# A change to a kernel

A Trainium2 kernel in raw Bass. Each change is traced through the code before it is run; then its result is given, and at the end why.

## The inputs

From the reference program:

~~~python
D_MODEL = 1024
BATCH = 1
SEQ = 256
DEPTH = 2
PLE_DIM = 256
D_FF = 2816
LN_EPS = 1e-5
DEEPNORM_ALPHA = (2 * DEPTH) ** 0.25
DEEPNORM_BETA = (8 * DEPTH) ** -0.25
MACARON_W = 0.5
RW_HEADS = 8
RW_HEAD = 64
RW_WIDTH = RW_HEADS * RW_HEAD
RW_DECAY_LORA = 64
RW_AAA_LORA = 64
RW_GATE_LORA = 160
RW_GN_EPS = 1e-5 * RW_HEAD
GLA_HEADS = 4
GLA_DK = 64
GLA_DV = 128
GLA_GATE_LORA = 16
GLA_GATE_NORM = 16.0
GLA_CHUNK = 64
GDN_HEADS = 4
GDN_DK = 128
GDN_DV = 128
GDN_CONV = 4
GDN_CHUNK = 64
HEAD_NORM_EPS = 1e-6
L2_EPS = 1e-6
N_BRANCH = 3
BRANCH_WIDTH = 512
RW_SPLITS = (RW_WIDTH, RW_WIDTH, RW_WIDTH, RW_DECAY_LORA, RW_AAA_LORA, RW_GATE_LORA)
GLA_SPLITS = (GLA_HEADS * GLA_DK, GLA_HEADS * GLA_DK, GLA_HEADS * GLA_DV, GLA_GATE_LORA, GLA_HEADS * GLA_DV)
GDN_QKV = GDN_HEADS * (2 * GDN_DK + GDN_DV)
GDN_SPLITS = (GDN_QKV, GDN_HEADS, GDN_HEADS, GDN_HEADS * GDN_DV)
RW_IN = sum(RW_SPLITS)
D_IN = sum(GROUP_SPLITS)
GRID_W = 64
CTX_LEN = 256
N_MIXERS = 2
def setup_inputs(seed=0):
    out = dict(first_inputs(seed))
    for name, value in second_inputs(seed + 1).items():
        if name != "x":
            out[name + "_2"] = value
    return out
def setup_inputs(seed=0):
    import zlib
    import numpy as np
    out = dict(_drawn_inputs(seed))
    spreads = {}
    factors = {'rw_w2': 8.0,
     'rw_a0': 8.0,
     'rw_a2': 3.638,
     'rw_k_k': 8.0,
     'rw_k_a': 8.0,
     'rw_r_k': 3.361,
     'rw_gn_g': 8.0,
     'rw_gn_b': 8.0,
     'gla_gk_w2': 8.0,
     'gla_norm_g': 8.0,
     'gdn_a_log': 3.57,
     'gdn_norm_g': 8.0,
     'ctx_2': 2.802,
     'norm_mix_w_2': 3.761,
     'attn_q_norm_2': 8.0,
     'attn_k_norm_2': 8.0,
     'hgrn_out_norm_2': 6.819,
     'norm_ffn_w_2': 3.311}
    for name, (base, spread) in spreads.items():
        noise = np.random.default_rng([zlib.crc32(name.encode()), seed]).standard_normal(out[name].shape)
        drawn = base * np.exp(spread * noise) if base else spread * noise
        out[name] = jnp.asarray(drawn.astype(out[name].dtype))
    for name, factor in factors.items():
        out[name] = (out[name] * factor).astype(out[name].dtype)
    return out
~~~

## The kernel

This version passes the check below. Parts that the changes do not touch are left out, as marked.

~~~python
from contextlib import ExitStack
import numpy as np
import concourse.bass as bass
from concourse import mybir
F32 = mybir.dt.float32
U32 = mybir.dt.uint32
ACT = mybir.ActivationFunctionType
ALU = mybir.AluOpType
AX = mybir.AxisListType
P = 128
D = 1024
KT = D // P
SEQ = 256
CTX = 256
DEPTH = 2
D_FF = 2816
FT = D_FF // P
# ... lines 18 to 21 left out
RING = 3
# ... lines 23 to 31 left out
        self.wait_ge, self.sem_inc = eng.wait_ge, eng.sem_inc
    def up(self, sem, n=1):
        self.raised[sem.name] = self.raised.get(sem.name, 0) + n
        return n
    def sent(self, sem):
        return self.raised[sem.name]
    def due(self, sem, n=1):
        self.seen[sem.name] = self.seen.get(sem.name, 0) + n
        return self.seen[sem.name]
class Banks:
    def __init__(self, banks, filled, freed):
        self.banks, self.filled, self.freed = banks, filled, freed
        self.opened = self.taken = 0
    def next_free(self):
        return self.opened + 1
    def free_bank(self):
        self.opened += 1
        return self.banks[(self.opened - 1) % len(self.banks)]
    def next_filled(self):
        return self.taken + 1
    def filled_bank(self):
        self.taken += 1
        return self.banks[(self.taken - 1) % len(self.banks)]
def constants():
    p, f = np.arange(P)[:, None], np.arange(P)[None, :]
    same = p // C == f // C
    parts = {"ident": p == f, "ones": np.ones((P, P)), "half_ones": same,
# ... lines 59 to 65 left out
    tok = np.arange(SEQ)
    pos = np.stack([tok // GRID_W, tok % GRID_W], 1).astype(np.float32)
    freq = np.float32(ROPE_THETA) ** (-(np.arange(AXIS_DIM // 2, dtype=np.float32) * np.float32(2.0) / np.float32(AXIS_DIM)))
# ... lines 69 to 75 stand in the diff
        cols.append(m.astype(np.float32))
        n += m.shape[1]
    at["causal2"] = (at["strictU"][0], 2 * P)
# ... lines 79 to 81 left out
def two_blocks(nc, a, out):
    ctx = ExitStack()
    with ctx:
        def sb(name, shape, dt=F32):
            return ctx.enter_context(nc.sbuf_tensor(name, shape, dt))
        def sem(name):
            return ctx.enter_context(nc.semaphore(name))
# ... lines 89 to 94 left out
        ada_ready = sem("ada_ready")
# ... lines 96 to 104 left out
        cols_free = sem("cols_free")
# ... lines 106 to 112 left out
        ctx_landed = sem("ctx_landed")
        ddecay_ready = sem("ddecay_ready")
        decay_ready = sem("decay_ready")
        diag_ready = sem("diag_ready")
# ... lines 117 to 123 left out
        dve_step = sem("dve_step")
# ... lines 125 to 143 left out
        lb_exp_ready = sem("lb_exp_ready")
        lb_max_ready = sem("lb_max_ready")
        lb_rows_landed = sem("lb_rows_landed")
# ... lines 147 to 202 left out
        xT_ready = sem("xT_ready")
        x_landed = sem("x_landed")
# ... lines 205 to 210 stand in the diff
        to_dve = Banks(psum[:4], dve_bank_filled, dve_bank_freed)
        to_act = Banks(psum[4:], act_bank_filled, act_bank_freed)
        ring = sb("ring", [P, RING, 8, 512])
        xtok = sb("xtok", [P, 2, D])
        ctok = sb("ctok", [P, 2, D])
        xT = sb("xT", [P, KT, 512])
        lnp = sb("lnp", [P, 2, D])
        cst = sb("cst", [P, CST_COLS])
        def const(name):
            off, n = CST_AT[name]
            return cst[:, off:off + n]
        ident, ones, half_ones, head_sel = const("ident"), const("ones"), const("half_ones"), const("head_sel")
# ... lines 223 to 225 left out
        rows = sb("rows", [P, P])
# ... lines 227 to 229 left out
        gnp = sb("gnp", [P, 2, 512])
# ... lines 231 to 237 stand in the diff
        arena_cols = (nc.sbuf_bytes_remaining - 64) // 4
        arena_cols -= arena_cols % 16
        arena = sb("arena", [P, arena_cols])
        def at(off, *shape):
            n = int(np.prod(shape))
            assert off + n <= arena_cols, (off, shape, arena_cols)
            v = arena[:, off:off + n]
            if len(shape) == 2:
                v = v.rearrange("p (a b) -> p a b", a=shape[0])
            if len(shape) == 3:
                v = v.rearrange("p (a b c) -> p a b c", a=shape[0], b=shape[1])
            if len(shape) == 4:
                v = v.rearrange("p (a b c d) -> p a b c d", a=shape[0], b=shape[1], c=shape[2])
            return v
        hid = arena[:, 0:FT * 512]
        silu_buf = at(FT * 512, 2, 512)
        block = ctx.enter_context(nc.Block())
# ... lines 255 to 273 left out
            def ffn(w_gate, g0, w_up, u0, w_down, modulation=None, marks=()):
                for b in range(FT // 2):
                    if b in marks:
                        modulation(1)
                    load((0, 0, k_rows(w_gate, g0 + 256 * b, 256)), (0, 256, k_rows(w_up, u0 + 256 * b, 256)))
                for half in range(2):
                    for k0 in range(0, FT, 8):
                        load((0, 0, k_rows(w_down, 512 * half, 512)[:, k0:min(k0 + 8, FT)]))
# ... lines 282 to 291 left out
        def first_loads(load, wide, ffn):
            ada = iter([(n // 12, n % 12 * 512) for n in range(DEPTH * 6 * D // 512)])
            def modulation(n):
                for _ in range(n):
# ... lines 296 to 303 stand in the diff
                wide(W[l], GLA0 + 1040, 512)
# ... lines 305 to 307 left out
                for n in range(3):
# ... lines 309 to 320 stand in the diff
                self.blocks = self.ada = 0
                self.to_release = 0
                self.landed = {}
            def mm(self, o, lhsT, rhs, start=True, stop=True):
                return self.e.matmul(o, lhsT, rhs, start=start, stop=stop, skip_group_check=True)
            def turn(self, o, x, n=P):
                return self.e.transpose(o, x, ident[0:n, 0:n])
            def release(self, mm):
                if self.to_release:
                    self.to_release -= 1
                    mm.then_inc(block_used, 1)
            def block(self, parts=1):
                n = self.blocks % RING
                self.landed[n] = self.landed.get(n, 0) + 16 * parts
                self.wait_ge(block_landed[n], self.landed[n])
                self.blocks += 1
                return ring[:, n]
            def used(self):
                self.to_release += 1
        def pe_program(eng):
            pe = Tensor(eng)
            pe.sem_inc(block_used, pe.up(block_used, RING))
# ... lines 343 to 359 stand in the diff
            for g in range(0, len(widths), per):
                pe.wait_ge(banks.freed, banks.next_free())
                bank = banks.free_bank()
                mine = widths[g:g + per]
                for j, w in enumerate(mine):
                    for k in range(KT):
# ... lines 366 to 369 left out
                        if j == len(mine) - 1 and k == KT - 1:
                            mm.then_inc(banks.filled, 1)
                    c0 += w
        def pe_tok(pe, blk, banks, c0, w, lhs, tts=(0, 1), K=KT, start=True, last=True, opened=None):
            if opened is None:
                opened = []
                for _ in tts:
                    pe.wait_ge(banks.freed, banks.next_free())
                    opened.append(banks.free_bank())
            for tt, bank in zip(tts, opened):
                for k in range(K):
                    mm = pe.mm(bank[:, 0:w], lhs(k, tt), blk[:, k, c0:c0 + w], start and k == 0, last and k == K - 1)
                    if k == 0:
                        pe.release(mm)
                    if last and k == K - 1:
                        mm.then_inc(banks.filled, 1)
            return opened
        def x_lhs(k, tt):
# ... lines 388 to 394 stand in the diff
                between(b)
                blk = pe.block(2)
                if T == SEQ:
                    pe_T(pe, blk, to_act, 0, [P, P], T)
                    pe_T(pe, blk, to_dve, 256, [P, P], T)
                else:
                    for j in range(2):
# ... lines 402 to 409 stand in the diff
                    blk = pe.block()
                    lhs = hid_lhs(T)
                    opened = pe_tok(pe, blk, to_dve, 0, 512, lambda k, tt: lhs(k0 + k, tt), tts, n, k0 == 0,
                                    k0 + n == FT, opened)
                    pe.used()
        def act_turn_x(act, tts):
# ... lines 416 to 424 left out
            act.sem_inc(xT_ready, act.up(xT_ready))
        def act_ffn(act, T, between=None):
            for g in range(FT * T // 512):
                if between:
                    between(g)
                act.wait_ge(to_act.filled, to_act.next_filled())
                bank = to_act.filled_bank()
                act.wait_ge(silu_used, act.due(silu_used))
                ins = act.e.activation(silu_buf[:, act.silus % 2], bank[:], ACT.Silu)
                ins.then_inc(to_act.freed, act.up(to_act.freed))
                act.wait_ge(to_act.freed, act.sent(to_act.freed))
                act.sem_inc(silu_ready, act.up(silu_ready))
                act.silus += 1
        def dve_ffn(dve, T, gate_rows=None):
# ... lines 439 to 452 left out
        def dve_residual_norm(dve, scale, gated=None):
# ... lines 454 to 487 left out
        def dve_ln_rows(dve, gain):
            v = nc.vector
            for tt in range(2):
# ... lines 491 to 496 left out
                ins = v.scalar_tensor_tensor(out=x, in0=lnp[:, 1], scalar=gain, in1=x, op0=ALU.mult, op1=ALU.add)
# ... lines 498 to 506 stand in the diff
                dve.wait_ge(x_turned, dve.due(x_turned))
# ... lines 508 to 510 left out
        def act_std(act, n=2):
            for _ in range(n):
                act.wait_ge(var_ready, act.due(var_ready))
                act.e.activation(small[:, 3:4], small[:, 2:3], ACT.Sqrt).then_inc(std_ready, act.up(std_ready))
                act.wait_ge(std_ready, act.sent(std_ready))
        def act_prepare_sqrt(act):
# ... lines 517 to 558 stand in the diff
# ... lines 559 to 1278 left out
        def act_levels(act, F, scale, forward=True, late_unit=None):
# ... lines 1280 to 1887 left out
        def dve_ple(dve):
            v = nc.vector
            def gated(half, tt, x):
                dve.wait_ge(ple_ready, dve.due(ple_ready))
                ins = v.tensor_tensor(p_gate[:, half, tt], p_gate[:, half, tt], p_proj[:, half, tt], ALU.mult)
                ins.then_inc(dve_step, dve.up(dve_step))
                dve.wait_ge(dve_step, dve.sent(dve_step))
                v.tensor_tensor(x, x, p_gate[:, half, tt], ALU.add).then_inc(dve_step, dve.up(dve_step))
                dve.wait_ge(dve_step, dve.sent(dve_step))
            return gated
        HID = FT * 512 + 1024
        xn = at(HID, 2, 2, D)
        MIX_W, FFN_W, ADA_B = 0, 16, 32
        mod = modp[:, 0:DEPTH * 96].rearrange("p (l a s) -> p l a s", l=DEPTH, s=2)
        Amod = modp[:, 208:272].rearrange("p (l w k s) -> p l w k s", l=DEPTH, w=2, k=KT)
        lbc = modp[:, 272:304]
        lb, omlb = lbc[:, 0:8], lbc[:, 8:16]
# ... lines 1905 to 1947 stand in the diff
        def act_ada_turn(act):
# ... lines 1949 to 1955 stand in the diff
# ... lines 1956 to 1986 left out
        def pe_norm_mod(pe, streams):
            for s in streams:
                pe.wait_ge(xn_ready, pe.due(xn_ready))
                for q in range(4):
                    pe.wait_ge(to_act.freed, to_act.next_free())
                    bank = to_act.free_bank()
                    for j in range(2):
                        for tt in range(2):
                            kt = 2 * q + j
                            o = j * SEQ + tt * P
                            mm = pe.turn(bank[:, o:o + P], xn[:, s, tt, kt * P:(kt + 1) * P])
                            if j and tt:
                                mm.then_inc(to_act.filled, 1)
        def act_norm_mod(act, l, which, streams):
            act_prepare_sqrt(act)
            for s in streams:
                for tt in range(2):
# ... lines 2004 to 2009 stand in the diff
                    bank = to_act.filled_bank()
                    for j in range(2):
                        kt = 2 * q + j
# ... lines 2013 to 2021 left out
            act.sem_inc(xT_ready, act.up(xT_ready))
# ... lines 2023 to 2043 left out
        def dve_norm_mod(dve, streams):
            for s in streams:
                for tt in range(2):
                    for half in range(2):
                        dve_half_stats(dve, stream_tok[s][:, tt, 512 * half:512 * half + 512], 2 * s + tt, half)
# ... lines 2049 to 2075 stand in the diff
                c_ = slice(half * 512, (half + 1) * 512)
                for s in streams:
                    for tt in range(2):
# ... lines 2079 to 2086 left out
                        dve_half_stats(dve, x, 2 * s + tt, half)
# ... lines 2088 to 2094 stand in the diff
        qk_tok = t(4, QKH * 64)
        av_tok = t(4, 256)
        kz = t(8, P)
# ... lines 2098 to 2101 left out
        asq = at(t.o, QKH * 64)
# ... lines 2103 to 2126 stand in the diff
                            o = (4 * q + k) * P
                            mm = pe.turn(bank[:, k * P:(k + 1) * P], src[:, o:o + P])
# ... lines 2129 to 2195 left out
        def attention_units():
# ... lines 2197 to 2204 stand in the diff
                        ins = e.copy(qk_tok[:, tt, half * 512:(half + 1) * 512], bank[:])
# ... lines 2206 to 2209 left out
                    e.copy(qk_tok[:, tt, 1024:1280], bank[:, 0:256]).then_inc(act_step, act.up(act_step))
                    act.wait_ge(act_step, act.sent(act_step))
# ... lines 2212 to 2228 stand in the diff
            act.sem_inc(qkT_ready, act.up(qkT_ready))
# ... lines 2230 to 2271 left out
        def dve_attention(dve):
            v = nc.vector
            v.memset(kz[:], 0.0).then_inc(dve_step, dve.up(dve_step))
# ... lines 2275 to 2281 stand in the diff
                v.tensor_tensor(sq3, x, x, ALU.mult).then_inc(dve_step, dve.up(dve_step))
# ... lines 2283 to 2300 left out
                if tt < 2:
# ... lines 2302 to 2318 left out
                    v.tensor_tensor(x1, tmp(0), tmp(1), ALU.subtract).then_inc(dve_step, dve.up(dve_step))
# ... lines 2320 to 2326 stand in the diff
                    ins = v.tensor_copy(kzv[:, :, par, 64 * par:64 * par + 64], x[:, 16:20])
# ... lines 2328 to 2332 left out
            banks = list(score_banks)
# ... lines 2334 to 2392 left out
        hQ = u(KT * SEQ)
# ... lines 2394 to 2398 left out
        hk = [[ctok[:].rearrange("p a b -> p (a b)").rearrange("p (k t) -> p k t", k=KT),
               hgate.rearrange("p a b -> p (a b)").rearrange("p (k t) -> p k t", k=KT)],
# ... lines 2401 to 2407 stand in the diff
            return x.rearrange("p k t -> p (k t)")
        def pe_hgrn(pe):
            pe.wait_ge(xT_ready, pe.due(xT_ready))
# ... lines 2411 to 2595 left out
        def dve_hgrn(dve):
# ... lines 2597 to 2713 left out
            for tt in range(2):
# ... lines 2715 to 2717 left out
                v.tensor_tensor(y, y, lnp[:, 1], ALU.mult).then_inc(dve_step, dve.up(dve_step))
# ... lines 2719 to 2723 left out
        def second_loads(load, wide, ffn):
# ... lines 2725 to 2728 left out
            for c0 in (2 * D, 4 * D, 0, 3 * D, D):
# ... lines 2730 to 2736 stand in the diff
            mm = pe.turn(bank[:, 0:P], rows[:])
            mm.then_inc(to_dve.filled, 1)
# ... lines 2739 to 2747 stand in the diff
            pe_norm_mod(pe, (0, 1))
            pe_hgrn(pe)
# ... lines 2750 to 2760 stand in the diff
            act_norm_mod(act, 1, 0, (0, 1))
# ... lines 2762 to 2766 left out
        def dve_parameters(dve):
            v = nc.vector
            dve.wait_ge(to_dve.filled, to_dve.next_filled())
# ... lines 2770 to 2776 stand in the diff
                v.tensor_tensor(mod[:, l], mod[:, l], b, ALU.add).then_inc(dve_step, dve.up(dve_step))
# ... lines 2778 to 2786 left out
            v.tensor_copy(lbc[:, 0:16], bank[:, 0:16]).then_inc(to_dve.freed, dve.up(to_dve.freed))
            dve.wait_ge(to_dve.freed, dve.sent(to_dve.freed))
            m_ = lbc[:, 16:24]
            v.tensor_tensor(m_, lbc[:, 0:8], lbc[:, 8:16], ALU.max).then_inc(dve_step, dve.up(dve_step))
            dve.wait_ge(dve_step, dve.sent(dve_step))
            v.tensor_tensor(lbc[:, 0:8], lbc[:, 0:8], m_, ALU.subtract).then_inc(dve_step, dve.up(dve_step))
            dve.wait_ge(dve_step, dve.sent(dve_step))
            ins = v.tensor_tensor(lbc[:, 8:16], lbc[:, 8:16], m_, ALU.subtract)
            ins.then_inc(lb_max_ready, dve.up(lb_max_ready))
            dve.wait_ge(lb_max_ready, dve.sent(lb_max_ready))
            dve.wait_ge(lb_exp_ready, dve.due(lb_exp_ready))
            v.tensor_tensor(m_, lbc[:, 0:8], lbc[:, 8:16], ALU.add).then_inc(dve_step, dve.up(dve_step))
# ... lines 2799 to 2801 left out
            v.tensor_tensor(lbc[:, 24:32], lbc[:, 0:8], m_, ALU.mult).then_inc(dve_step, dve.up(dve_step))
            dve.wait_ge(dve_step, dve.sent(dve_step))
            v.tensor_tensor(lbc[:, 16:24], lbc[:, 8:16], m_, ALU.mult).then_inc(dve_step, dve.up(dve_step))
# ... lines 2805 to 2808 left out
            v.tensor_tensor(lb, lbc[:, 16:24], lbc[:, 24:32], ALU.subtract).then_inc(dve_step, dve.up(dve_step))
            dve.wait_ge(dve_step, dve.sent(dve_step))
            v.tensor_scalar(omlb, lb, -1.0, 1.0, ALU.mult, ALU.add).then_inc(dve_step, dve.up(dve_step))
# ... lines 2812 to 2820 stand in the diff
# ... lines 2821 to 2825 left out
            for tt in range(2):
                dve_rstd(dve, tt)
                ins = v.scalar_tensor_tensor(out=xtok[:, tt], in0=xtok[:, tt], scalar=small[:, 4:5], in1=lnp[:, 1],
# ... lines 2829 to 2835 stand in the diff
            e.dma_start(rows[16:32, :], a["norm_ffn_w_2"].rearrange("l (r p) -> (l r) p", p=P)).then_inc(rows2_landed, 16)
# ... lines 2837 to 2847 stand in the diff
            e.dma_start(cst[:, LVL0:LVL0 + 3 * P], a["cst"][:, LVL0:LVL0 + 3 * P]).then_inc(lvl_landed, 16)
            pool.wait_ge(lnp_free, pool.due(lnp_free))
            e.dma_start(lnp[:, 1], a["hgrn_out_norm_2"][0:1, :].broadcast_to([P, D])).then_inc(out_norm_landed, 16)
            pool.wait_ge(out_norm_used, pool.due(out_norm_used))
            e.dma_start(lnp[:, 1], a["final_norm_w_2"].rearrange("(a n) -> a n", a=1).broadcast_to([P, D])
# ... lines 2853 to 2896 stand in the diff
            dve.sem_inc(x_ready, dve.up(x_ready))
# ... lines 2898 to 2909 stand in the diff
            def ln(l, n):
                for j, w in enumerate((a["ln_g"], a["ln_b"])):
                    e.dma_start(lnp[:, j], w[l, n:n + 1, :].broadcast_to([P, D])).then_inc(ln_landed, 16)
            for l in range(DEPTH):
# ... lines 2914 to 2917 left out
                for n in range(1, 4):
                    if n > 1:
# ... lines 2920 to 2925 stand in the diff
            sp_program(eng)
        @block.tensor
        def _(eng):
            pe_program(eng)
        @block.scalar
        def _(eng):
# ... lines 2932 to 2970 left out
~~~

## The check

Each version is built for the chip and then run in the instruction-level simulator with its race detector on. The run must end, and the outputs must be finite and agree with the reference within bounds. A version can fail by a data race, a semaphore race, a deadlock, NaN or inf, wrong values, a read of memory that it has not written, or a refusal by the build. The simulator fills memory that was never written with NaN and refuses most reads of bytes that still belong to an earlier tile.

## Change 1, to the kernel above

~~~diff
--- before.py
+++ after.py
@@ -69,7 +69,6 @@
     ang = (pos[:, :, None] * freq).astype(np.float32)
     table = np.stack([np.cos(ang), np.sin(ang)], 1).reshape(SEQ // P, P, 2 * AXIS_DIM)
     parts["rope"] = table.transpose(1, 0, 2).reshape(P, -1)
-    parts["pair_sel"] = p % 32 == np.arange(2)[None, :]
     at, cols, n = {}, [], 0
     for name, m in parts.items():
         at[name] = (n, m.shape[1])
@@ -205,6 +204,7 @@
         x_ready = sem("x_ready")
         x_rows_ready = sem("x_rows_ready")
         x_turned = sem("x_turned")
+        xT_dve_ready = sem("xT_dve_ready")
         xn_ready = sem("xn_ready")
         block_landed = [sem(f"block_landed{i}") for i in range(RING)]
         psum = [ctx.enter_context(nc.psum_tensor(f"bank{i}", [P, 512], F32)) for i in range(8)]
@@ -231,7 +231,7 @@
         normg = sb("normg", [P, 2, P])
         ab_par = sb("ab_par", [P, 2, 4])
         modp = sb("modp", [P, 304])
-        rope, pair_sel = const("rope"), const("pair_sel")
+        rope = const("rope")
         LVL0 = CST_AT["lvl"][0]
         ln_cols = cst[:, LVL0:LVL0 + P]
         c_wide = cst[:, LVL0 + P:LVL0 + 3 * P].rearrange("p (k m) -> p k m", k=KT)
@@ -296,8 +296,8 @@
                     l2, c0 = next(ada)
                     wide(a["ada_w_2"][l2], c0, 512)
             for l in range(DEPTH):
-                ffn(a["ffn_w1"][l, 0], 0, a["ffn_w3"][l, 0], 0, a["ffn_w2"][l, 0], modulation, IN_FFN[0])
-                modulation(IN_TRANSITION[0])
+                ffn(a["ffn_w1"][l, 0], 0, a["ffn_w3"][l, 0], 0, a["ffn_w2"][l, 0], modulation, IN_FFN)
+                modulation(IN_TRANSITION[l][0])
                 wide(W[l], 1536, 288)
                 wide(W[l], 0, 1536)
                 wide(W[l], GLA0, 1024)
@@ -309,12 +309,12 @@
                     wide(W[l], GATE0 + 1024 * n, 1024)
                     load((None, 0, k_rows(a["w_branch"][l, n], 0, 1024)))
                 wide(a["w_o"][l], 0, 1024)
-                modulation(IN_TRANSITION[1])
-                ffn(a["ffn_w1"][l, 1], 0, a["ffn_w3"][l, 1], 0, a["ffn_w2"][l, 1], modulation, IN_FFN[1])
-                modulation(IN_TRANSITION[2])
+                modulation(IN_TRANSITION[l][1])
+                ffn(a["ffn_w1"][l, 1], 0, a["ffn_w3"][l, 1], 0, a["ffn_w2"][l, 1], modulation, IN_FFN)
+                modulation(IN_TRANSITION[l][2])
                 load((None, 0, k_rows(a["ple_w_proj"][l], 0, 1024)))
                 wide(a["ple_w_gate"][l], 0, 1024)
-                modulation(IN_TRANSITION[3])
+                modulation(IN_TRANSITION[l][3])
         class Tensor(Side):
             def __init__(self, eng):
                 super().__init__(eng)
@@ -343,17 +343,17 @@
             pe.wait_ge(consts_landed, pe.due(consts_landed, 16))
             first_pe(pe)
             second_pe(pe)
-        def pe_turn_x(pe, tts):
+        def pe_turn_x(pe, tts, banks):
             for tt, src in tts:
                 pe.wait_ge(x_ready, pe.due(x_ready))
                 for q in range(2):
-                    pe.wait_ge(to_act.freed, to_act.next_free())
-                    bank = to_act.free_bank()
+                    pe.wait_ge(banks[q].freed, banks[q].next_free())
+                    bank = banks[q].free_bank()
                     for k in range(4):
                         kt = 4 * q + k
                         mm = pe.turn(bank[:, k * P:(k + 1) * P], src[:, kt * P:(kt + 1) * P])
                         if k == 3:
-                            mm.then_inc(to_act.filled, 1)
+                            mm.then_inc(banks[q].filled, 1)
         def pe_T(pe, blk, banks, c0, widths, T=SEQ, x=None):
             x = xT if x is None else x
             per = 512 // T
@@ -388,7 +388,7 @@
             return xT[:, k, tt * P:(tt + 1) * P]
         def hid_lhs(T):
             return lambda k, tt: hid[:, k * T + tt * P:k * T + (tt + 1) * P]
-        def pe_ffn(pe, T, between):
+        def pe_ffn(pe, T, between, before_down=None, between_halves=None):
             tts = tuple(range(T // P))
             pe.wait_ge(xT_ready, pe.due(xT_ready))
             for b in range(FT // 2):
@@ -402,8 +402,12 @@
                         pe_T(pe, blk, to_act, j * P, [P], T)
                         pe_T(pe, blk, to_dve, 256 + j * P, [P], T)
                 pe.used()
+            if before_down:
+                before_down()
             pe.wait_ge(hidden_ready, pe.due(hidden_ready))
             for half in range(2):
+                if half and between_halves:
+                    between_halves()
                 opened = None
                 for k0 in range(0, FT, 8):
                     n = min(8, FT - k0)
@@ -498,9 +502,12 @@
                 ins.then_inc(dve_step, dve.up(dve_step))
                 dve.wait_ge(dve_step, dve.sent(dve_step))
             dve.sem_inc(ln_used, dve.up(ln_used))
-        def dve_layer_norm(dve, scale, gated=None, last=False):
+        def dve_layer_norm(dve, l, n, scale, gated=None):
+            last = (l, n) == (DEPTH - 1, 3)
             dve.wait_ge(ln_landed, dve.due(ln_landed, 32))
             dve_residual_norm(dve, scale, gated)
+            if not last:
+                dve_ln_turn(dve, l, n, 1, 1)
             dve_ln_rows(dve, 1.0 if last else ALPHA)
         def dve_scale_x(dve):
             for tt in range(2):
@@ -517,42 +524,60 @@
             ins = act.e.activation(small[:, 60:61], ones[:, 0:1], ACT.Sqrt)
             ins.then_inc(act_step, act.up(act_step))
             act.wait_ge(act_step, act.sent(act_step))
-        def act_ln_turn(act, l, n, tt, between=None):
-            for q in range(2):
+        def act_ln_turn(act, l, n, tt, qs, between=None):
+            for q in qs:
                 act.wait_ge(to_act.filled, to_act.next_filled())
                 bank = to_act.filled_bank()
                 for k in range(4):
-                    kt = 4 * q + k
-                    g = ln_cols[:, 32 * l + 8 * n + kt:32 * l + 8 * n + kt + 1]
-                    b = ln_cols[:, 64 + 32 * l + 8 * n + kt:64 + 32 * l + 8 * n + kt + 1]
-                    ins = act.e.activation(xT[:, kt, tt * P:(tt + 1) * P], bank[:, k * P:(k + 1) * P], ACT.Identity,
+                    g, b = ln_gb(l, n, 4 * q + k)
+                    ins = act.e.activation(xT[:, 4 * q + k, tt * P:(tt + 1) * P], bank[:, k * P:(k + 1) * P], ACT.Identity,
                                            scale=g, bias=b)
                     done = to_act.freed if k == 3 else act_step
                     ins.then_inc(done, act.up(done))
                     act.wait_ge(done, act.sent(done))
-                if between and q == 0:
-                    between()
+                    if between and q == 0 and k == 2:
+                        between()
             act.sem_inc(x_turned, act.up(x_turned))
+        def ln_gb(l, n, kt):
+            o = 32 * l + 8 * n + kt
+            return ln_cols[:, o:o + 1], ln_cols[:, 64 + o:65 + o]
+        def dve_ln_turn(dve, l, n, tt, q):
+            dve.wait_ge(to_dve.filled, to_dve.next_filled())
+            bank = to_dve.filled_bank()
+            for k in range(4):
+                g, b = ln_gb(l, n, 4 * q + k)
+                ins = nc.vector.tensor_scalar(xT[:, 4 * q + k, tt * P:(tt + 1) * P], bank[:, k * P:(k + 1) * P], g, b,
+                                              ALU.mult, ALU.add)
+                done = to_dve.freed if k == 3 else dve_step
+                ins.then_inc(done, dve.up(done))
+                dve.wait_ge(done, dve.sent(done))
+            dve.sem_inc(xT_dve_ready, dve.up(xT_dve_ready))
         def act_transition(act, l, n):
             act_prepare_sqrt(act)
             act_std(act, 1)
-            act_ln_turn(act, l, n, 0, lambda: act_std(act, 1))
-            rest = IN_TRANSITION[n]
-            act_ada_product(act)
-            act_ln_turn(act, l, n, 1)
+            act_ln_turn(act, l, n, 0, (0, 1), lambda: act_std(act, 1))
+            products = IN_TRANSITION[l][n]
+            if products:
+                act_ada_product(act)
+            act_ln_turn(act, l, n, 1, (0,))
             act.sem_inc(xT_ready, act.up(xT_ready))
-            for _ in range(rest - 1):
+            for _ in range(products - 1):
+                act_ada_turn(act)
                 act_ada_product(act)
+            if products:
                 act_ada_turn(act)
-            act_ada_turn(act)
-        def pe_transition(pe, n):
-            pe_turn_x(pe, X2[:1])
-            pe_ada_product(pe)
-            pe_turn_x(pe, X2[1:])
-            for _ in range(IN_TRANSITION[n] - 1):
+        def pe_transition(pe, l, n):
+            pe_turn_x(pe, X2[:1], (to_act, to_act))
+            products = IN_TRANSITION[l][n]
+            if products:
                 pe_ada_product(pe)
+            pe_turn_x(pe, X2[1:], (to_act, to_dve))
+            for _ in range(products - 1):
                 pe_ada_turn(pe)
-            pe_ada_turn(pe)
+                pe_ada_product(pe)
+            if products:
+                pe_ada_turn(pe)
+            pe.wait_ge(xT_dve_ready, pe.due(xT_dve_ready))
         X2 = [(0, xtok[:, 0]), (1, xtok[:, 1])]
         class Bump:
             def __init__(self, start):
@@ -1905,43 +1930,42 @@
         stream_tok = (xtok, ctok)
         SH1, SC1, GT1, SH2, SC2, GT2 = range(6)
         ADA_BLOCKS = DEPTH * 6 * D // 512
-        ada_rows = at(arena_cols - 2 * 512, 2, 512)
-        ln_rows = at(arena_cols - 3 * 512, P)
-        IN_TRANSITION = (2, 2, 2, 1)
-        IN_FFN = ((2, 5, 8), (2, 5))
-        assert sum(IN_TRANSITION) + sum(len(m) for m in IN_FFN) == ADA_BLOCKS // DEPTH
+        ada_rows = at(arena_cols - 2 * P, 2, P)
+        ln_rows = at(arena_cols - 3 * P, P)
+        lb_rows = at(arena_cols - 3 * P, P)
+        IN_TRANSITION = ((2, 2, 2, 2), (2, 2, 0, 0))
+        IN_FFN = (2, 5, 8)
+        assert sum(sum(n) for n in IN_TRANSITION) + 2 * DEPTH * len(IN_FFN) == ADA_BLOCKS
         def pe_ada_product(pe):
             blk = pe.block()
             pe.wait_ge(to_act.freed, to_act.next_free())
             bank = to_act.free_bank()
             for k in range(KT):
-                quarter = slice(32 * (k % 4), 32 * (k % 4) + 32)
-                mm = pe.mm(bank[quarter, :], c_wide[:, k], blk[:, k, :], k < 4, k >= 4)
-                if k == 0:
-                    pe.release(mm)
-                if k == KT - 1:
-                    mm.then_inc(to_act.filled, 1)
+                for j in range(4):
+                    mm = pe.mm(bank[32 * j:32 * j + 32, 0:P], c_wide[:, k], blk[:, k, j * P:(j + 1) * P],
+                               k == 0, k == KT - 1)
+                    if k == j == 0:
+                        pe.release(mm)
+                    if k == KT - 1 and j == 3:
+                        mm.then_inc(to_act.filled, 1)
             pe.used()
         def pe_ada_turn(pe):
             pe.wait_ge(ada_rows_ready, pe.due(ada_rows_ready))
             pe.wait_ge(to_act.freed, to_act.next_free())
             bank = to_act.free_bank()
-            for j in range(4):
-                mm = pe.mm(bank[:, 2 * j:2 * j + 2], ada_rows[:, pe.ada % 2, j * P:(j + 1) * P], pair_sel)
-                if j == 3:
-                    mm.then_inc(to_act.filled, 1)
+            pe.turn(bank[:, 0:P], ada_rows[:, pe.ada % 2]).then_inc(to_act.filled, 1)
             pe.ada += 1
-        def ffn_ada(marks, product, turn):
+        def ffn_ada(product, turn):
             def between(b):
-                if b - 1 in marks:
+                if b - 1 in IN_FFN:
                     turn()
-                if b in marks:
+                if b in IN_FFN:
                     product()
             return between
         def act_ada_product(act):
             act.wait_ge(to_act.filled, to_act.next_filled())
             bank = to_act.filled_bank()
-            act.e.copy(ada_rows[:, act.ada_rows % 2], bank[:]).then_inc(to_act.freed, act.up(to_act.freed))
+            act.e.copy(ada_rows[:, act.ada_rows % 2], bank[:, 0:P]).then_inc(to_act.freed, act.up(to_act.freed))
             act.wait_ge(to_act.freed, act.sent(to_act.freed))
             act.sem_inc(ada_rows_ready, act.up(ada_rows_ready))
             act.ada_rows += 1
@@ -1949,7 +1973,9 @@
             act.wait_ge(to_act.filled, to_act.next_filled())
             bank = to_act.filled_bank()
             n = act.ada
-            act.e.copy(modp[:, 8 * n:8 * n + 8], bank[:, 0:8]).then_inc(to_act.freed, act.up(to_act.freed))
+            ins = act.e.copy(modp[:, 8 * n:8 * n + 8].rearrange("p (j s) -> p j s", s=2),
+                             bank[:, 0:P].rearrange("p (j m) -> p j m", j=4)[:, :, 0:2])
+            ins.then_inc(to_act.freed, act.up(to_act.freed))
             act.wait_ge(to_act.freed, act.sent(to_act.freed))
             act.ada += 1
         def pe_turn_c(pe):
@@ -2004,6 +2030,8 @@
                     act.wait_ge(var_ready, act.due(var_ready))
                     act.e.activation(small[:, 3:4], small[:, 2:3], ACT.Sqrt).then_inc(std_ready, act.up(std_ready))
                     act.wait_ge(std_ready, act.sent(std_ready))
+            act_norm_evict(act, l, which, streams)
+        def act_norm_evict(act, l, which, streams):
             for s in streams:
                 for q in range(4):
                     act.wait_ge(to_act.filled, to_act.next_filled())
@@ -2049,27 +2077,26 @@
                     dve_norm_tile(dve, s, tt)
         def dve_gate_rows(dve, l, which, streams, diag):
             v = nc.vector
-            for s in streams:
-                for q in range(2):
-                    for k in range(4):
-                        kt = 4 * q + k
-                        v.tensor_scalar(diag[:, k * P:(k + 1) * P], ident, mod[:, l, which * KT + kt, s:s + 1], None,
-                                               ALU.mult).then_inc(dve_step, dve.up(dve_step))
-                        dve.wait_ge(dve_step, dve.sent(dve_step))
-                    dve.sem_inc(diag_ready, dve.up(diag_ready))
-                    dve.wait_ge(to_dve.filled, to_dve.next_filled())
-                    bank = to_dve.filled_bank()
-                    ins = v.tensor_copy(lnp[:, s, q * 512:(q + 1) * 512], bank[:])
-                    ins.then_inc(to_dve.freed, dve.up(to_dve.freed))
-                    dve.wait_ge(to_dve.freed, dve.sent(to_dve.freed))
+            groups = [(s, q) for s in streams for q in range(2)]
+            for i, (s, q) in enumerate(groups):
+                k0 = which * KT + 4 * q
+                ins = v.tensor_tensor(diag[:, i].rearrange("p (k n) -> p k n", k=4), ident.unsqueeze(1).broadcast_to([P, 4, P]),
+                                      mod[:, l, k0:k0 + 4, s:s + 1].broadcast_to([P, 4, P]), ALU.mult)
+                ins.then_inc(diag_ready, dve.up(diag_ready))
+                dve.wait_ge(diag_ready, dve.sent(diag_ready))
+            for s, q in groups:
+                dve.wait_ge(to_dve.filled, to_dve.next_filled())
+                bank = to_dve.filled_bank()
+                ins = v.tensor_copy(lnp[:, s, q * 512:(q + 1) * 512], bank[:])
+                ins.then_inc(to_dve.freed, dve.up(to_dve.freed))
+                dve.wait_ge(to_dve.freed, dve.sent(to_dve.freed))
         def pe_gate_rows(pe, streams, diag):
-            for s in streams:
-                for q in range(2):
-                    pe.wait_ge(diag_ready, pe.due(diag_ready))
-                    pe.wait_ge(to_dve.freed, to_dve.next_free())
-                    bank = to_dve.free_bank()
-                    mm = pe.mm(bank[:], ones, diag)
-                    mm.then_inc(to_dve.filled, 1)
+            for i in range(2 * len(streams)):
+                pe.wait_ge(diag_ready, pe.due(diag_ready))
+                pe.wait_ge(to_dve.freed, to_dve.next_free())
+                bank = to_dve.free_bank()
+                mm = pe.mm(bank[:], ones, diag[:, i])
+                mm.then_inc(to_dve.filled, 1)
         def dve_gated_residual(dve, streams, tmp, norm=True):
             v = nc.vector
             for half in range(2):
@@ -2088,7 +2115,7 @@
                         if norm and half:
                             dve_norm_tile(dve, s, tt)
         gtmp_row = at(HID + 4 * D, 512)
-        diag = at(HID + 4 * D + 512, 512)
+        diag = at(HID + 4 * D + 512, 4, 512)
         t = Bump(0)
         QKH = 20
         oT = t(8, 512)
@@ -2103,24 +2130,26 @@
         rope_t = Pb[:].rearrange("p a b c -> p (a b c)")
         qkn = at(t.o + QKH * 64, 2, 64)
         am = at(t.o + QKH * 64 + P, 64)
-        adiag = at(t.o + QKH * 64 + P + 64, 512)
+        adiag = at(t.o + QKH * 64 + P + 64, 4, 512)
+        QKV_ORDER = (2, 3, 0, 1)
         def pe_attention(pe):
             pe.wait_ge(xT_ready, pe.due(xT_ready))
-            blks = []
-            for tt in range(5):
-                for b in range(3 if tt < 4 else 0):
-                    if tt == 0:
-                        blks.append(pe.block())
-                    pe_tok(pe, blks[b], to_act, 0, 512, x_lhs, (tt,))
-                if tt == 3:
+            blks = [pe.block() for _ in range(3)]
+            for n in range(5):
+                for b in range(3 if n < 4 else 0):
+                    pe_tok(pe, blks[b], to_act, 0, 512, x_lhs, (QKV_ORDER[n],))
+                if n == 3:
                     for _ in range(3):
                         pe.used()
-                if tt == 0:
+                if n == 0:
+                    pe_norm_mod(pe, (0,))
+                    continue
+                if n == 1:
                     pe_gate_rows(pe, (0, 1), adiag)
-                    continue
+                    pe.wait_ge(xT_ready, pe.due(xT_ready))
                 pe.wait_ge(qk_tile_ready, pe.due(qk_tile_ready))
-                for src, n in ((qk_tok[:, tt - 1], 2), (kz[:].rearrange("p a b -> p (a b)"), 2)):
-                    for q in range(n):
+                for src in (qk_tok[:, QKV_ORDER[n - 1]], kz[:].rearrange("p a b -> p (a b)")):
+                    for q in range(2):
                         pe.wait_ge(to_act.freed, to_act.next_free())
                         bank = to_act.free_bank()
                         for k in range(4):
@@ -2197,8 +2226,9 @@
             return [(h, s) for s in range(2) for h in range(16)]
         def act_attention(act):
             e = act.e
-            for tt in range(5):
-                if tt < 4:
+            for n in range(5):
+                if n < 4:
+                    tt = QKV_ORDER[n]
                     for half in range(2):
                         act.wait_ge(to_act.filled, to_act.next_filled())
                         bank = to_act.filled_bank()
@@ -2212,17 +2242,20 @@
                     e.copy(av_tok[:, tt], bank[:, 256:512]).then_inc(to_act.freed, act.up(to_act.freed))
                     act.wait_ge(to_act.freed, act.sent(to_act.freed))
                     act.sem_inc(qkv_ready, act.up(qkv_ready))
-                if tt:
+                if n == 0:
+                    act_norm_evict(act, 0, 0, (0,))
+                else:
+                    t0 = QKV_ORDER[n - 1] * P
                     for dst in (qT, kTz):
                         for q in range(2):
                             act.wait_ge(to_act.filled, to_act.next_filled())
                             bank = to_act.filled_bank()
-                            ins = e.copy(dst[:, 4 * q:4 * q + 4, (tt - 1) * P:tt * P],
+                            ins = e.copy(dst[:, 4 * q:4 * q + 4, t0:t0 + P],
                                          bank[:].rearrange("p (k t) -> p k t", k=4))
                             ins.then_inc(to_act.freed, act.up(to_act.freed))
                             act.wait_ge(to_act.freed, act.sent(to_act.freed))
                     act.sem_inc(qk_tile_turned, act.up(qk_tile_turned))
-                if tt < 4:
+                if n < 4:
                     act.wait_ge(qk_var_ready, act.due(qk_var_ready))
                     e.activation(am[:, 0:20], am[:, 0:20], ACT.Sqrt).then_inc(qk_std_ready, act.up(qk_std_ready))
                     act.wait_ge(qk_std_ready, act.sent(qk_std_ready))
@@ -2275,7 +2308,7 @@
             dve.wait_ge(dve_step, dve.sent(dve_step))
             dve_gate_rows(dve, 0, GT1, (0, 1), adiag)
             dve.wait_ge(qk_norm_landed, dve.due(qk_norm_landed, 32))
-            for tt in range(4):
+            for tt in QKV_ORDER:
                 dve.wait_ge(qkv_ready, dve.due(qkv_ready))
                 x = qk_tok[:, tt].rearrange("p (h n) -> p h n", n=64)
                 sq3 = asq.rearrange("p (h n) -> p h n", n=64)
@@ -2320,7 +2353,7 @@
                     dve.wait_ge(dve_step, dve.sent(dve_step))
                     v.tensor_tensor(x2, tmp(2), tmp(3), ALU.add).then_inc(dve_step, dve.up(dve_step))
                     dve.wait_ge(dve_step, dve.sent(dve_step))
-                if tt:
+                if tt != QKV_ORDER[0]:
                     dve.wait_ge(qk_tile_turned, dve.due(qk_tile_turned))
                 kzv = kz[:].rearrange("p (g r) n -> p g r n", r=2)
                 for par in range(2):
@@ -2401,7 +2434,7 @@
               [xT_halves[:, 0], xT_halves[:, 1]]]
         ho = ctok
         h_tmp = hF[:, 0:D]
-        hdiag = hQ[:, 0:512]
+        hdiag = hQ[:, 0:1024].rearrange("p (a n) -> p a n", a=2)
         hrow_tmp = hQ[:, 512:1024]
         lvl_batches = [[(h, tt) for h in range(4 * b, 4 * b + 4)] for tt in range(2) for b in range(2)]
         def flat(x):
@@ -2730,7 +2763,7 @@
                 wide(w_, c0, D)
             wide(a["hgrn_w_o_2"][0], 0, D)
             ffn(a["ffn_w_in_2"][1], 0, a["ffn_w_in_2"][1], D_FF, a["ffn_w_out_2"][1])
-        def second_pe(pe):
+        def pe_parameters(pe):
             pe.wait_ge(rows2_landed, pe.due(rows2_landed, 16 * 4))
             pe.wait_ge(to_dve.freed, to_dve.next_free())
             bank = to_dve.free_bank()
@@ -2739,9 +2772,14 @@
             pe.wait_ge(lb_rows_landed, pe.due(lb_rows_landed, 16))
             pe.wait_ge(to_dve.freed, to_dve.next_free())
             bank = to_dve.free_bank()
-            mm = pe.turn(bank[:, 0:16], rows[0:16, :], 16)
+            mm = pe.turn(bank[:, 0:16], lb_rows[0:16, :], 16)
             mm.then_inc(to_dve.filled, 1)
-            pe_norm_mod(pe, (0, 1))
+        def act_parameters(act):
+            act.sem_inc(ada_ready, act.up(ada_ready))
+            act.wait_ge(lb_max_ready, act.due(lb_max_ready))
+            act.e.activation(lbc[:, 0:16], lbc[:, 0:16], ACT.Exp).then_inc(lb_exp_ready, act.up(lb_exp_ready))
+            act.wait_ge(lb_exp_ready, act.sent(lb_exp_ready))
+        def second_pe(pe):
             pe_attention(pe)
             pe_norm_mod(pe, (0, 1))
             pe_ffn(pe, 512, gate_rows_at(lambda: pe_gate_rows(pe, (0, 1), diag)))
@@ -2750,11 +2788,7 @@
             pe_norm_mod(pe, (0,))
             pe_ffn(pe, SEQ, gate_rows_at(lambda: pe_gate_rows(pe, (0,), diag)))
         def second_act(act):
-            act.sem_inc(ada_ready, act.up(ada_ready))
-            act.wait_ge(lb_max_ready, act.due(lb_max_ready))
-            act.e.activation(lbc[:, 0:16], lbc[:, 0:16], ACT.Exp).then_inc(lb_exp_ready, act.up(lb_exp_ready))
-            act.wait_ge(lb_exp_ready, act.sent(lb_exp_ready))
-            act_norm_mod(act, 0, 0, (0, 1))
+            act_std(act)
             act_attention(act)
             act_norm_mod(act, 0, 1, (0, 1))
             act_ffn(act, 512)
@@ -2770,7 +2804,6 @@
             bank = to_dve.filled_bank()
             v.tensor_copy(cols[:], bank[:, 0:P]).then_inc(to_dve.freed, dve.up(to_dve.freed))
             dve.wait_ge(to_dve.freed, dve.sent(to_dve.freed))
-            dve.sem_inc(cols_free, dve.up(cols_free))
             dve.wait_ge(ada_ready, dve.due(ada_ready))
             for l in range(DEPTH):
                 b = cols[:, ADA_B + 48 * l:ADA_B + 48 * (l + 1)].unsqueeze(2).broadcast_to([P, 48, 2])
@@ -2812,9 +2845,7 @@
             dve.wait_ge(dve_step, dve.sent(dve_step))
         def second_dve(dve):
             v = nc.vector
-            dve_parameters(dve)
-            dve.wait_ge(ctx_landed, dve.due(ctx_landed, 16))
-            dve_norm_mod(dve, (0, 1))
+            dve_norm_mod(dve, (0,))
             dve_attention(dve)
             dve_ffn(dve, 512, lambda: dve_gate_rows(dve, 0, GT2, (0, 1), diag))
             dve_gated_residual(dve, (0, 1), gtmp_row)
@@ -2829,7 +2860,7 @@
                                                     op0=ALU.mult, op1=ALU.mult)
                 ins.then_inc(result_ready, dve.up(result_ready))
                 dve.wait_ge(result_ready, dve.sent(result_ready))
-        def second_pool(pool):
+        def pool_second_inputs(pool):
             e = pool.e
             pool.wait_ge(cols_free, pool.due(cols_free))
             e.dma_start(rows[0:16, :], a["norm_mix_w_2"].rearrange("l (r p) -> (l r) p", p=P)).then_inc(rows2_landed, 16)
@@ -2837,11 +2868,12 @@
             for l in range(DEPTH):
                 e.dma_start(rows[32 + 48 * l:80 + 48 * l, :], a["ada_b_2"][l].rearrange("(r p) -> r p", p=P)
                             ).then_inc(rows2_landed, 16)
+            e.dma_start(lb_rows[0:16, :], a["hgrn_lb_logits_2"].rearrange("l (r p) -> (l r) p", p=P)
+                        ).then_inc(lb_rows_landed, 16)
+            e.dma_start(ctok[:], a["ctx_2"][0].rearrange("(t p) d -> p t d", p=P)).then_inc(ctx_landed, 16)
+        def second_pool(pool):
+            e = pool.e
             pool.wait_ge(ln_used, pool.due(ln_used))
-            e.dma_start(ctok[:], a["ctx_2"][0].rearrange("(t p) d -> p t d", p=P)).then_inc(ctx_landed, 16)
-            pool.wait_ge(cols_free, pool.due(cols_free))
-            e.dma_start(rows[0:16, :], a["hgrn_lb_logits_2"].rearrange("l (r p) -> (l r) p", p=P)
-                        ).then_inc(lb_rows_landed, 16)
             for j, n in enumerate(("attn_q_norm_2", "attn_k_norm_2")):
                 e.dma_start(qkn[:, j], a[n][0:1, :].broadcast_to([P, 64])).then_inc(qk_norm_landed, 16)
             pool.wait_ge(ln_cols_used, pool.due(ln_cols_used))
@@ -2853,44 +2885,44 @@
                         ).then_inc(final_norm_landed, 16)
         def first_pe(pe):
             pe_turn_c(pe)
-            pe_turn_x(pe, X2)
+            pe_turn_x(pe, X2, (to_act, to_act))
             pe.wait_ge(c_cols_ready, pe.due(c_cols_ready))
-            ada = [ffn_ada(marks, lambda: pe_ada_product(pe), lambda: pe_ada_turn(pe)) for marks in IN_FFN]
+            ada = ffn_ada(lambda: pe_ada_product(pe), lambda: pe_ada_turn(pe))
             for l in range(DEPTH):
-                pe_ffn(pe, SEQ, ada[0])
-                pe_transition(pe, 0)
+                last = l == DEPTH - 1
+                pe_ffn(pe, SEQ, ada)
+                pe_transition(pe, l, 0)
                 pe_mix(pe, l)
-                pe_transition(pe, 1)
-                pe_ffn(pe, SEQ, ada[1])
-                pe_transition(pe, 2)
+                pe_transition(pe, l, 1)
+                if last:
+                    pe_ffn(pe, SEQ, ada, lambda: pe_parameters(pe), lambda: pe_norm_mod(pe, (1,)))
+                else:
+                    pe_ffn(pe, SEQ, ada)
+                pe_transition(pe, l, 2)
                 pe_ple(pe)
-                if l < DEPTH - 1:
-                    pe_transition(pe, 3)
-                else:
-                    for _ in range(IN_TRANSITION[3]):
-                        pe_ada_product(pe)
-                        pe_ada_turn(pe)
+                if not last:
+                    pe_transition(pe, l, 3)
         def first_act(act):
             act_turn_c(act)
             act_turn_x(act, X2)
-            ada = [ffn_ada(marks, lambda: act_ada_product(act), lambda: act_ada_turn(act)) for marks in IN_FFN]
+            ada = ffn_ada(lambda: act_ada_product(act), lambda: act_ada_turn(act))
             for l in range(DEPTH):
-                act_ffn(act, SEQ, ada[0])
+                last = l == DEPTH - 1
+                act_ffn(act, SEQ, ada)
                 act_transition(act, l, 0)
                 act_mix(act, l)
                 act_transition(act, l, 1)
-                act_ffn(act, SEQ, ada[1])
+                act_ffn(act, SEQ, ada)
+                if last:
+                    act_parameters(act)
+                    act_norm_mod(act, 0, 0, (1,))
                 act_transition(act, l, 2)
                 act_ple(act)
-                if l < DEPTH - 1:
+                if not last:
                     act_transition(act, l, 3)
-                else:
-                    act_prepare_sqrt(act)
-                    for _ in range(IN_TRANSITION[3]):
-                        act_ada_product(act)
-                        act_ada_turn(act)
-                    act_std(act)
             act.sem_inc(ln_cols_used, act.up(ln_cols_used))
+            act_prepare_sqrt(act)
+            act_std(act)
         def first_dve(dve):
             dve.wait_ge(x_landed, dve.due(x_landed, 16))
             dve.sem_inc(x_ready, dve.up(x_ready))
@@ -2898,12 +2930,16 @@
             dve_scale_x(dve)
             for l in range(DEPTH):
                 dve_ffn(dve, SEQ)
-                dve_layer_norm(dve, 0.5)
+                dve_layer_norm(dve, l, 0, 0.5)
                 dve_mix(dve, l)
-                dve_layer_norm(dve, 1.0)
+                dve_layer_norm(dve, l, 1, 1.0)
                 dve_ffn(dve, SEQ)
-                dve_layer_norm(dve, 0.5)
-                dve_layer_norm(dve, 1.0, dve_ple(dve), last=(l == DEPTH - 1))
+                if l == DEPTH - 1:
+                    dve_parameters(dve)
+                    dve.wait_ge(ctx_landed, dve.due(ctx_landed, 16))
+                    dve_norm_mod(dve, (1,))
+                dve_layer_norm(dve, l, 2, 0.5)
+                dve_layer_norm(dve, l, 3, 1.0, dve_ple(dve))
         def first_pool(pool):
             e = pool.e
             e.dma_start(cst[:], a["cst"]).then_inc(consts_landed, 16)
@@ -2920,6 +2956,8 @@
                         pool.wait_ge(ln_used, pool.due(ln_used))
                     ln(l, n)
                     if n == 2:
+                        if l == DEPTH - 1:
+                            pool_second_inputs(pool)
                         pool_ple(pool, l)
         @block.sync
         def _(eng):
~~~

### Trace

1. Hunks in order.
   - `pair_sel` goes; semaphore `xT_dve_ready` is added.
   - Loads use `IN_TRANSITION[l][n]` and one `IN_FFN`.
   - `pe_turn_x` takes a bank group per q.
   - `pe_ffn` gains `before_down` and `between_halves`.
   - `dve_layer_norm` and `dve_ln_turn` move tile 1, q 1 to VectorE through `to_dve`.
   - `act_ln_turn` and the transitions are reordered.
   - `ada_rows` shrinks to 2x128; `lb_rows` takes the `ln_rows` address. Products go to four 32-partition strips, and turns become one transpose.
   - `act_norm_evict` is split out; gate rows use a diag buffer per group (`diag`, `adiag` with 4, `hdiag` with 2).
   - Attention runs tiles in order (2, 3, 0, 1), takes three ring blocks first and normalises stream 0 inside.
   - Parameters, context load and stream 1 normalisation move into the last FFN of the first block.

2. Product count: `IN_TRANSITION` sums to 8 + 4 = 12, and four FFNs with three marks give 12. `ADA_BLOCKS` = 2·6·1024/512 = 24, so the assert holds. The last product is at mark 8 of the fourth FFN and its turn is at b = 9 of 11, before `act_parameters` raises `ada_ready`. The loader issues the same counts in the same places. Closed.

3. Does the new product accumulate correctly? `bank[32 * j:32 * j + 32, 0:P]` has start at k = 0 for each j. The Trainium skill's PSUM page makes the cleared region bank × written quadrant, so four strips in four quadrants do not clear each other. Row 32j+s holds stream s of column group j. The transpose puts it in column 32j+s, and `[:, :, 0:2]` copies it to 8n+2j+s, the layout `mod` reads. Closed.

4. Transition order on `to_act`, products = 2: PE does x0 q0, x0 q1, product, x1 q0, turn, product, turn. ACT evicts q0, q1, product, q0, turn, product, turn. These match. With 0 products both drop the same items. x1 q1 goes to `to_dve` and is taken by `dve_ln_turn` in `dve_layer_norm`, and the last norm (1, 3) has neither. `ln_gb` pointer scalars are SBUF columns and there is one PSUM tensor input, which is legal. Closed.

5. Last FFN of layer 1. PE fills two parameter banks in `to_dve`, half 0 takes two more, then `pe_norm_mod(pe, (1,))` waits `xn_ready`. VectorE runs `dve_parameters` and frees the two parameter banks, then `dve_norm_mod(dve, (1,))`. ACT finishes its 11 silus, raises `ada_ready`, does Exp after `lb_max_ready`, then the square roots and four evictions. Half 1 reuses the two freed banks. Pool issues `pool_second_inputs` after `ln(1, 2)`, which does not depend on that FFN's end. No cycle here. Whether other buffers of the first block share `ctok` or `xn` is in left-out lines.

6. `xT_ready` numbering. `act_norm_mod(act, 0, 0, (1,))` now adds an increment before that of `act_transition(act, 1, 2)`. If `pe_ple` waits once, its threshold is met by the earlier one, so that wait no longer covers ACT's tile 1, q 0 write. `xT_dve_ready` covers only VectorE's quarter. Reuse of the four `to_act` banks may still order it: opening the fourth bank after the transition waits for that quarter's free. `pe_ple` is left out, so this is a possible race only. `pe_attention`'s two waits then take the transition's increment and the later stream 0 one.

7. Gate rows. VectorE writes four diag tiles, each raising `diag_ready`; PE consumes one per group, and VectorE copies in the same order. `hdiag` covers hQ columns 0 to 1023 and `hrow_tmp` is 512 to 1023, an overlap. `dve_gate_rows` waits both `to_dve.filled`, so PE has read both tiles before a later VectorE write to `hrow_tmp`. Closed for these two names.

8. Does attention's rotation stall? At n = 0 PE fills three banks for tile 2, then four normalisation banks, which ACT evicts in that order. At n = 1 three banks for tile 3 are free without ACT, then `pe_gate_rows` unblocks VectorE, which then produces `qk_var_ready` for ACT. The second `xT_ready` wait precedes tile 0. That order is sound, provided PE gets past the first lines.

9. The first lines: `blks = [pe.block() for _ in range(3)]`. The old code called `pe.block()` and then `pe_tok` for each b at tt = 0. Is it safe to wait for all three blocks before any matmul? The release is deferred: `used` does only `self.to_release += 1`, and `release(mm)` attaches `mm.then_inc(block_used, 1)` to the next matmul that calls it. So the last block before attention is returned only by a later matmul.

10. Numbers. `RING` = 3, and PE starts with `pe.up(block_used, RING)`, three credits. Let the last PLE block be B, in slot B mod 3. Attention's blocks are B+1, B+2 and B+3, since `wide` makes 512-column blocks (the three `blks`). B+3 has slot (B+3) mod 3, the slot of B. Credits stand at 3 + B while B is unreleased, enough for loads numbered 0 to B+2. Load B+3 needs B's release.

11. Could something release B first? Before the change the layer 1 tail ran `pe_ada_product`, whose first matmul calls `pe.release(mm)`; its own block was then returned by attention's first `pe_tok`, which ran after only one `pe.block()`. Now `pe_ple` is followed directly by `second_pe`, which begins with `pe_attention`: the `if not last:` skips `pe_transition`, and the product loop and `pe_norm_mod` are gone. Nothing between calls `release`. `pe_ple` is left out, but B can be marked used safely only after its last matmul, and within the printed `Tensor` class `used` raises no semaphore. A direct raise inside `pe_ple`, or a `release(mm)` there after `used`, would be an escape; no printed line shows one.

12. Consequence. Blocks B+1 and B+2 land. The third `pe.block()` executes `self.wait_ge(block_landed[n], self.landed[n])` for B's slot. SP waits for `block_used`, which only a `pe_tok` matmul behind that PE wait would raise. PE waits for SP and SP for PE. ACT then waits on `to_act.filled` and VectorE on gate-row banks, so all stop. The later three-block hold is no answer, because its releases also need those matmuls.

13. Ranking. The stall of step 12 holds on every schedule, given deferred release. The `xT_ready` shift of step 6 is earlier in time but only possible, and bank reuse may close it. The forecast is a deadlock at the entry of `pe_attention`.

Verdict before the run: it deadlocks (chance of passing: 6 in 100).

### Result

The version deadlocked.

~~~text
DeadlockException: Deadlock detected!
simulate(): machine quiescent with 7 timeline(s) still parked — deadlock:
  Core 0: PE waits for SP, SP waits for PE.
  Core 0: PE is stuck at I-7502 (EventSemaphore, just before kernel.py:325): block_landed2 (Sem223) is 1024 and must be >= 1040. SP I-391 (DMACopy, kernel.py:272) would add 16, but SP is stuck at it; 24 more instructions would add to it.
  Core 0: SP is stuck at I-391 (DMACopy, kernel.py:272): block_used (Sem110) is 146 and must be >= 147. PE I-7503 (Matmult, kernel.py:325) would add 1, but comes 1 instruction after I-7502, where PE is stuck; 50 more instructions would add to it.
  Core 0: DVE is stuck at I-16591 (TensorCopy, kernel.py:2090): dve_bank_filled (Sem133) is 455 and must be >= 456. PE I-7579 (Matmult, kernel.py:325) would add 1, but comes 67 instructions after I-7502, where PE is stuck; 208 more instructions would add to it.
  Core 0: PL is stuck at I-18467 (DMACopy, kernel.py:2882): lnp_free (Sem165) is 0 and must be >= 1. DVE I-17579 (EventSemaphore, just before kernel.py:2083) would add 1, but comes 579 instructions after I-16591, where DVE is stuck.
  Core 0: ACT is stuck at I-12194 (TensorCopy, kernel.py:2235): act_bank_filled (Sem103) is 279 and must be >= 280. PE I-7510 (Matmult, kernel.py:325) would add 1, but comes 8 instructions after I-7502, where PE is stuck; 216 more instructions would add to it.
~~~

## Trying a fix

Steps 9 to 12 found it: PE waits for `block_landed2` 1040, SP for `block_used` 147, the increment on the next matmul. Each block must be taken beside its `pe_tok`. Step 6's added `xT_ready` increment is consumed after the last FFN instead.

~~~diff
--- before.py
+++ after.py
@@ -2134,8 +2134,9 @@
         QKV_ORDER = (2, 3, 0, 1)
         def pe_attention(pe):
-            pe.wait_ge(xT_ready, pe.due(xT_ready))
-            blks = [pe.block() for _ in range(3)]
+            blks = []
             for n in range(5):
                 for b in range(3 if n < 4 else 0):
+                    if n == 0:
+                        blks.append(pe.block())
                     pe_tok(pe, blks[b], to_act, 0, 512, x_lhs, (QKV_ORDER[n],))
                 if n == 3:
@@ -2897,4 +2898,5 @@
                 if last:
                     pe_ffn(pe, SEQ, ada, lambda: pe_parameters(pe), lambda: pe_norm_mod(pe, (1,)))
+                    pe.wait_ge(xT_ready, pe.due(xT_ready))
                 else:
                     pe_ffn(pe, SEQ, ada)
~~~

The first `pe_tok` now needs one landed block, and its first matmul returns the last PLE block before the third is awaited. The moved `xT_ready` wait keeps the total, leaving the stream 0 increment for the second wait in `pe_attention`. That balance assumes one wait in the left-out `pe_ple`. Arena overlaps or races later in attention, never reached before, remain the main risk. Chance of passing: 77 in 100.

The patched version passed the check.

The pass confirms the cure of the deadlock: each block is again taken beside its `pe_tok`, and only the up-front wait for three blocks is given up. The "must" in the try is too strict: with one block still unreturned, two could be awaited before the first matmul, and only the third could not. The moved `xT_ready` wait rests on a guess at the left-out `pe_ple`. No printed run shows a race there or tests that hunk alone, so it may add more order than needed. The patched version was not run on a chip.

## Why change 1 failed

The rule comes from the code: a block marked by `used` returns its credit only at a later matmul that goes through `release(mm)`, one credit per such matmul, so before the next one PE can hold or await at most `RING` blocks, those not yet returned included. Before the change, attention's first `pe_tok` ran after a single `pe.block()` and gave the held credit back.

A chip would be expected to hang as well (not run): the Trainium skill's page on hangs lists unsatisfiable semaphore waits as a cause.

The trace in hindsight. The forecast was right, by the real cause; steps 9 to 12 decided it.

Step 8 has one false phrase: "three banks for tile 3 are free without ACT". `to_act` has four banks and seven were opened at n = 0, so openings 8, 9 and 10 reuse those of 4, 5 and 6, which ACT must first evict. ACT does so before its `qk_var_ready` wait, so the conclusion stands.

Steps 5, 6 and 11 leaned on left-out lines. The message settles step 11: no direct raise in `pe_ple` returned the block. The `xT_ready` shift of step 6 was not what stopped the run. The patched version takes the stream 1 increment before `pe_transition(pe, l, 2)`, so that one wait in `pe_ple`, if it has one, covers the transition's own increment.

To carry over. When a change takes several ring blocks before the first matmul, or removes work ahead of such a point, add the blocks it takes to those whose return is still deferred to a later matmul; the sum must not exceed the ring size.
